# A change to a kernel

A Trainium2 kernel in Tile. Each change is traced through the code before it is run; then its result is given, and at the end why.

## The inputs

From the reference program:

~~~python
D_MODEL = 1024
BATCH = 1
SEQ = 1024
DEPTH = 1
CHUNK = 64
EPS = 1e-6
SSD_WIDTH = D_MODEL
SSD_HEAD_DIM = 64
SSD_HEADS = SSD_WIDTH // SSD_HEAD_DIM
SSD_GROUPS = 2
SSD_STATE = 128
SSD_CONV = 4
SSD_XBC = SSD_WIDTH + 2 * SSD_GROUPS * SSD_STATE
SC_WIDTH = D_MODEL
SC_GROUPS = 16
SC_CONV = 3
MIX_WIDTH = SSD_WIDTH + SC_WIDTH
IN_SIZES = (SSD_WIDTH, SSD_XBC, SSD_HEADS, SC_WIDTH, SC_WIDTH, SC_WIDTH)
IN_COLS = SSD_WIDTH + SSD_XBC + SSD_HEADS + 3 * SC_WIDTH
FFN_HIDDEN = 2816
FFN_CONV = 3
DT_MIN = 0.001
DT_MAX = 0.1
kernel_name = "hybrid_ssd_shortconv_adaln_block"
_first_inputs = setup_inputs
_narrow_inputs = setup_inputs
~~~

The reference program's inputs, by name, type and shape:

~~~text
x: float32 [1, 1024, 1024]
c: float32 [1, 1024]
w_ada: float32 [1, 1024, 6144]
b_ada: float32 [1, 6144]
norm1_w: float32 [1, 1024]
w_in: float32 [1, 1024, 5648]
ssd_conv_w: float32 [1, 4, 1536]
ssd_conv_b: float32 [1, 1536]
dt_bias: float32 [1, 16]
a_log: float32 [1, 16]
d_skip: float32 [1, 16]
ssd_norm_w: float32 [1, 1024]
sc_conv_w: float32 [1, 3, 1024]
sc_norm_w: float32 [1, 1024]
w_out: float32 [1, 2048, 1024]
norm2_w: float32 [1, 1024]
w_up: float32 [1, 1024, 5632]
ffn_conv_w: float32 [1, 3, 5632]
ffn_conv_b: float32 [1, 5632]
w_down: float32 [1, 2816, 1024]
final_norm_w: float32 [1024]
~~~

## The kernel

This version passes the check below. Parts that the changes do not touch are left out, as marked.

~~~python
from contextlib import ExitStack
import numpy as np
import concourse.bass as bass
import concourse.tile as tile
from concourse import mybir
from concourse._compat import with_exitstack
F32 = mybir.dt.float32
F32R = mybir.dt.float32r
I32 = mybir.dt.int32
AF = mybir.ActivationFunctionType
ALU = mybir.AluOpType
P = 128
T = 1024
D = 1024
ND = D // P
NT = T // P
NH = 16
HD = 64
NF = 22
EPS = 1e-6
CH = NT * NH
V_N1, V_CW, V_CB, V_SW, V_SN, V_YN, V_N2 = 0, 8, 56, 68, 92, 100, 108
V_FW, V_FB, V_C, V_BA = 116, 248, 292, 300
NV = 348
C_ID, C_CC, C_IN, C_SU, C_ON, C_SEL, C_SI = 0, 128, 256, 384, 512, 640, 672
NC = 688
@with_exitstack
def block_kernel(ctx: ExitStack, tc: tile.TileContext, x, crow, w_adat, w_m, w_z, w_dt,
                 w_out, w_up, w_down, vecs, rows, fnw, consts, out):
    nc = tc.nc
    PSUM = bass.MemoryType.PSUM
    left, right = "left", "right"
    pc = ctx.enter_context(tc.tile_pool(name="pc", bufs=1, side=left))
    ph = tc.alloc_tile_pool(name="ph", bufs=32, side=left)
    pw = tc.alloc_tile_pool(name="pw", bufs=4, side=left)
    pt = tc.alloc_tile_pool(name="pt", bufs=4, side=left)
    psm = ctx.enter_context(tc.tile_pool(name="psm", bufs=2, side=right))
    pd = ctx.enter_context(tc.tile_pool(name="pd", bufs=1, space=bass.MemoryType.DRAM))
    pg = ctx.enter_context(tc.tile_pool(name="pg", bufs=2, space=PSUM))
    ps = ctx.enter_context(tc.tile_pool(name="ps", bufs=4, space=PSUM))
    uid = [0]
    def nm(s):
        uid[0] += 1
        return f"{s}{uid[0]}"
    def big():
        return pg.tile([P, T], F32, tag="pg", name=nm("pg"))
    def bank():
        return ps.tile([P, 512], F32, tag="ps", name=nm("ps"))
    def hhalf(dt=F32R):
        return ph.tile([P, 512], dt, tag="H", name=nm("H"))
    def hpage():
        return hhalf(), hhalf()
    def small(dt=F32):
        return psm.tile([P, 512], dt, tag="sm", name=nm("sm"))
    def tpage(dt=F32):
        return pt.tile([P, T], dt, tag="T", name=nm("T"))
    def halves(page):
        return page[:, 0:512], page[:, 512:]
    def rawpage():
        return pw.tile([P, 1024], F32, tag="raw", bufs=3, name=nm("raw"))
    vec = pc.tile([P, NV], F32, name="vec")
    cst = pc.tile([P, NC], F32, name="cst")
    rw = pc.tile([P, 3, NH], F32, name="rw")
    ident = cst[:, C_ID:C_ID + P]
    ones = cst[:, C_ON:C_ON + P]
    def col(i):
        return vec[:, i:i + 1]
    def rsqrt(src, n, inv, space=None):
        def t_():
            return space.pop() if space else pc.tile([P, n], F32, tag=f"rs{n}", bufs=8,
                                                     name=nm("rs"))
# ... lines 72 to 86 left out
        return y
    def split(hi, lo, src, scale=None, eng=None):
        if scale is None:
            nc.scalar.activation(hi, src, AF.Copy)
            (eng or nc.vector).tensor_tensor(lo, src, hi.bitcast(F32), op=ALU.subtract)
        else:
            nc.scalar.activation(hi, src, AF.Copy, scale=scale)
            nc.vector.scalar_tensor_tensor(lo, src, scale, hi.bitcast(F32), op0=ALU.mult,
                                           op1=ALU.subtract)
    def mm3(o, ah, al, bh, bl, start, stop):
        nc.tensor.matmul(o, ah, bh, start=start, stop=False)
        nc.tensor.matmul(o, ah, bl, start=False, stop=False)
        nc.tensor.matmul(o, al, bh, start=False, stop=stop)
    def gemm_ct(w, hT, lT):
        o = big()
        wh = w[0].rearrange("p (k c) -> p k c", c=P)
        wl = w[1].rearrange("p (k c) -> p k c", c=P)
        for hf in range(2):
            s = slice(hf * 512, hf * 512 + 512)
            for k in range(ND):
                mm3(o[:, s], wh[:, k, :], wl[:, k, :], hT[k][hf], lT[k][hf],
                    k == 0, k == ND - 1)
        return o
    def load_w(src, fold=None, pool=None):
        raw = rawpage()
        nc.sync.dma_start(raw, src)
        if fold is not None:
            r2 = raw.rearrange("p (k c) -> p k c", c=512)
            nc.vector.tensor_tensor(r2, r2, fold.unsqueeze(1).to_broadcast([P, 2, 512]),
                                    op=ALU.mult)
        pool = pool or pw
        h = pool.tile([P, 1024], F32R, tag="wh", bufs=None if pool is pw else 2, name=nm("wh"))
        l = pool.tile([P, 1024], F32R, tag="wl", bufs=None if pool is pw else 2, name=nm("wl"))
        split(h, l, raw)
        return h, l
    def crow_in(t):
        nc.sync.dma_start(t, crow.partition_broadcast(P))
        nc.scalar.activation(t, t, AF.Silu)
        return t
    def mod_tile(name):
        return pc.tile([P, ND], F32, name=name)
    def mod_sum(t, sec, k, cr, raw=None):
        raw = rawpage() if raw is None else raw
        nc.sync.dma_start(raw, w_adat[sec * ND + k])
        nc.vector.scalar_tensor_tensor(raw, raw, 1.0, cr, op0=ALU.mult, op1=ALU.mult,
                                       accum_out=t[:, k:k + 1])
    def mod_shift(t, k, n, sec):
        b = V_BA + sec * ND + k
        nc.vector.tensor_tensor(t[:, k:k + n], t[:, k:k + n], vec[:, b:b + n], op=ALU.add)
    def mod_scale(t, k, n, sec, nv):
        mod_shift(t, k, n, sec)
        nc.vector.scalar_tensor_tensor(t[:, k:k + n], t[:, k:k + n], 1.0,
                                       vec[:, nv + k:nv + k + n], op0=ALU.add, op1=ALU.mult)
    def gate_out(t, sec):
        mod_shift(t, 0, ND, sec)
        o = bank()
        nc.tensor.transpose(o[:ND, 0:P], t, ident)
        gt = pc.tile([ND, P], F32, tag="gt", name=nm("gt"))
        nc.scalar.activation(gt, o[:ND, 0:P], AF.Copy)
        gd = pd.tile([D], F32, name=nm("gd"))
        nc.sync.dma_start(gd.rearrange("(k p) -> k p", p=P), gt)
        return gd
    px = tc.alloc_tile_pool(name="px", bufs=1, side=right)
    X = px.tile([P, NT, D], F32, name="X")
    a1 = tc.alloc_tile_pool(name="a1", bufs=1, side=left)
    ssq = pc.tile([P, NT], F32, name="ssq")
    A1c, sh1 = mod_tile("A1c"), mod_tile("sh1")
    b1p = mod_tile("b1p")
    def bcpage():
        return a1.tile([P, T], F32, tag="BC", bufs=4, name=nm("bc"))
    def mod1(k):
        mod_sum(A1c, 1, k, cr, bcpage())
        nc.vector.tensor_scalar(A1c[:, k:k + 1], A1c[:, k:k + 1], b1p[:, k:k + 1], col(V_N1 + k),
                                op0=ALU.add, op1=ALU.mult)
        mod_sum(sh1, 0, k, cr, bcpage())
        nc.gpsimd.tensor_tensor(sh1[:, k:k + 1], sh1[:, k:k + 1], col(V_BA + k), op=ALU.add)
    def xload(q):
        for c in range(q * 4, q * 4 + 4):
            nc.sync.dma_start(X[:, c, :], x[c * P:(c + 1) * P, :])
    def xnorm(q):
        for c in range(q * 4, q * 4 + 4):
            junk = a1.tile([P, D], F32, tag="seg", bufs=2, name=nm("junk"))
# ... lines 169 to 183 left out
    nc.sync.dma_start(vec, vecs)
    nc.gpsimd.tensor_scalar(b1p, vec[:, V_BA + ND:V_BA + 2 * ND], 1.0, None, op0=ALU.add)
    xnorm(0)
    mod1(0)
# ... lines 188 to 195 left out
    def gpart(j, k, q):
        s = slice(q * 512, q * 512 + 512)
        ks = slice(k * P, (k + 1) * P)
        mm3(g8[j][:, s], w8[j][0][:, ks], w8[j][1][:, ks], hT[k][q], lT[k][q],
            k == 0, k == ND - 1)
    for k in range(ND):
# ... lines 202 to 204 left out
        for q in range(2):
            s = slice(q * 512, q * 512 + 512)
            o = bank()
            for i in range(4):
                nc.tensor.transpose(o[:, i * P:(i + 1) * P],
# ... lines 210 to 214 left out
        if k == 0:
# ... lines 216 to 218 left out
            wdr = a1.tile([P, ND, NH], F32, tag="cb", bufs=2, name="wdr")
# ... lines 220 to 222 left out
    for k in range(ND):
        for q in range(2):
            gpart(1, k, q)
    odt = [bank(), bank()]
    for k in range(ND):
        for q in range(2):
# ... lines 229 to 233 left out
    px = tc.alloc_tile_pool(name="px2", bufs=4, side=right, reuse_waits="tile")
    def xquarter(dt=F32):
        return px.tile([P, 4, 512], dt, tag="xq", name=nm("xq"))
    xq = [[xquarter(), xquarter()] for g in range(2)]
    def xv(c, g):
        return xq[g][c // 4][:, c % 4, :]
    dts = a1.tile([2 * NH, T], F32, tag="seg", bufs=2, name="dts")
    for hf in range(2):
        nc.vector.tensor_copy(dts[:, hf * 512:hf * 512 + 512], odt[hf][:2 * NH, :])
    o = bank()
    for c in range(NT):
        nc.tensor.matmul(o[:, c * NH:(c + 1) * NH], dts[:, c * P:(c + 1) * P],
                         cst[:2 * NH, C_SI:C_SI + NH], start=True, stop=True)
    def sm(name):
        return pc.tile([P, CH], F32, name=name)
    def hb(a):
        return a.unsqueeze(1).to_broadcast([P, NT, NH])
    def v3(a):
        return a.rearrange("p (c h) -> p c h", h=NH)
    dt, ccv, Ein, Dec, Cd = sm("dt"), sm("ccv"), sm("Ein"), sm("Dec"), sm("Cd")
    aneg = pc.tile([P, NH], F32, name="aneg")
# ... lines 255 to 272 left out
    nc.vector.tensor_tensor(v3(ac), v3(dt), hb(aneg), op=ALU.mult)
    o = bank()
    for i, cc in enumerate((C_CC, C_IN, C_SU, C_ON)):
        nc.tensor.matmul(o[:, i * P:(i + 1) * P], cst[:, cc:cc + P], ac, start=True, stop=True)
    nc.vector.tensor_copy(ccv, o[:, 0:P])
    ncv = sm("ncv")
    nc.vector.tensor_scalar(ncv, o[:, 0:P], -1.0, None, op0=ALU.mult)
    for i, d in ((1, Ein), (2, Dec), (3, Cd)):
        nc.scalar.activation(d, o[:, i * P:(i + 1) * P], AF.Exp)
    o = bank()
    nc.tensor.transpose(o[:, 0:P], ccv, ident)
    nc.scalar.activation(ccT, o[:, 0:P], AF.Copy)
    ccd = pd.tile([CH * P], F32, name="ccd")
    nc.sync.dma_start(ccd.rearrange("(p t) -> p t", t=P), ccT)
    B = [None, None]
    Cm = [None, None]
    def to_time(t, j):
        for q in range(2):
            o = bank()
            for i in range(4):
                c = q * 4 + i
                nc.tensor.transpose(o[:, i * P:(i + 1) * P], t[:, c * P:(c + 1) * P], ident)
            nc.scalar.activation(xq[j // 4][q][:, :, j % 4 * P:(j % 4 + 1) * P],
                                 o.rearrange("p (c d) -> p c d", d=P), AF.Copy)
    late = []
    def flush():
        while late:
            late.pop(0)()
# ... lines 301 to 317 left out
    NQ = NF // 2
    tdn = [[pd.tile([P, T], F32, name=f"tdn{i}{q}") for q in range(2)] for i in range(NQ)]
    def sub(o, i0, i1, eng=None):
        (eng or nc.vector).tensor_tensor(o, i0, i1, op=ALU.subtract)
    def combine(i, src, dst, pages):
        pages0 = pages
        if i % 2 == 0 or pages:
            pages = pages or [a1.tile([P, T], F32, tag="seg", bufs=2, name=nm("cmb")) for q in range(2)]
            (a, c), (b, d) = [halves(t) for t in pages]
            io = [(t, slice(0, T), q) for q, t in enumerate(pages)]
        else:
            a, b, c = [a1.tile([P, 512], F32, tag="st", bufs=3, name=nm("cmb")) for q in range(3)]
            d = a1.tile([P, 512], F32, tag="xd", bufs=1, name=nm("cmb"))
            io = [(t, slice(h * 512, h * 512 + 512), q) for t, h, q in
                  ((a, 0, 0), (b, 0, 1), (d, 1, 1), (c, 1, 0))]
        for t, s, q in io:
            nc.sync.dma_start(t, src[q][:, s])
        eng = nc.gpsimd if pages0 else None
        sub(a, b, a, eng)
        sub(b, d, b)
        sub(d, d, a, eng)
        sub(c, c, d)
        for t, s, q in io:
            nc.sync.dma_start(dst[q][:, s], t)
    tout = [[pd.tile([P, T], F32, name=f"tout{i}{q}") for q in range(2)] for i in range(8)]
    cmb = list(range(NQ + 8))
    tmv = [[pd.tile([P, T], F32, name=f"tmv{k}{q}") for q in range(2)] for k in range(4)]
    def whole(o, k, q):
        nc.vector.tensor_tensor(o, hT[k][q].bitcast(F32), lT[k][q].bitcast(F32), op=ALU.add)
    def combine_h(k):
        a, b = halves(tpage())
        c, d = small(), small()
        whole(a, k, 1)
# ... lines 351 to 359 left out
    def combine_w(i, pages=None):
        w, t = (w_out, tout[i]) if i < 8 else (w_down, tdn[i - 8])
        m = i if i < 8 else i - 8
        combine(i, [w[0, m], w[1, m]], t, pages)
    g1, g2 = mod_tile("g1"), mod_tile("g2")
    NCMB = (1, 1, 2, 1, 2, 1, 2, 1, 2, 1)
    for n, j in enumerate((10, 11, 0, 1, 2, 3, 4, 5, 6, 7)):
        g = gemm_ct(load_w(w_m[j]), hT, lT)
        flush()
        xbc(j, g)
        for i in [cmb.pop(0) for _ in range(NCMB[n])]:
            combine_w(i)
        if n in (1, 3, 5, 7):
            combine_h(n // 2)
    state = [None, None]
    def ssd(c, g):
        cs = slice(c * P, (c + 1) * P)
        xg = xv(c, g)
        i0 = c * NH + g * 8
        seg = a1.tile([P, 8, P], F32, tag="seg", bufs=2, name=nm("seg"))
        nc.sync.dma_start(seg.rearrange("p h t -> p (h t)"),
                          ccd[i0 * P:(i0 + 8) * P].partition_broadcast(P))
        nc.vector.tensor_tensor(seg, seg, ccv[:, i0:i0 + 8].unsqueeze(2).to_broadcast([P, 8, P]),
                                op=ALU.min)
        for h in range(8):
            nc.scalar.activation(seg[:, h, :], seg[:, h, :], AF.Exp,
                                 bias=ncv[:, i0 + h:i0 + h + 1])
        o = bank()
        nc.tensor.matmul(o[:, 0:P], B[g][:, cs], Cm[g][:, cs], start=True, stop=True)
        nc.tensor.transpose(o[:, P:2 * P], B[g][:, cs], ident)
        cb = a1.tile([P, P], F32, tag="cb", bufs=2, name=nm("cb"))
        nc.vector.tensor_tensor(cb, o[:, 0:P], cst[:, C_IN:C_IN + P], op=ALU.mult)
        bt = a1.tile([P, P], F32, tag="bt", bufs=2, name=nm("bt"))
        nc.scalar.activation(bt, o[:, P:2 * P], AF.Copy)
        nc.vector.tensor_tensor(seg, seg, cb.unsqueeze(1).to_broadcast([P, 8, P]),
                                op=ALU.mult)
        def hv(a):
            return a.rearrange("p (h d) -> p h d", d=HD)
        def hc(a):
            return a[:, i0:i0 + 8].unsqueeze(2).to_broadcast([P, 8, HD])
        xd = a1.tile([P, 512], F32, tag="xd", bufs=1, name=nm("xd"))
        nc.vector.tensor_tensor(hv(xd), hv(xg), hc(dt), op=ALU.mult)
        y = bank()
        for h in range(8):
            nc.tensor.matmul(y[:, h * HD:(h + 1) * HD], seg[:, h, :],
                             xd[:, h * HD:(h + 1) * HD], start=True, stop=True)
        nc.gpsimd.tensor_tensor(hv(xg), hv(xg),
                                rw[:, 2, g * 8:g * 8 + 8].unsqueeze(2).to_broadcast(
                                    [P, 8, HD]), op=ALU.mult)
        nc.vector.tensor_tensor(xg, y, xg, op=ALU.add)
        if c > 0:
            yo = bank()
            nc.tensor.matmul(yo, Cm[g][:, cs], state[g], start=True, stop=True)
            tp = small()
            nc.vector.tensor_tensor(hv(tp), hv(yo), hc(Ein), op=ALU.mult)
            nc.vector.tensor_tensor(xg, xg, tp, op=ALU.add)
        if c < NT - 1:
            dx = small()
            nc.gpsimd.tensor_tensor(hv(dx), hv(xd), hc(Dec), op=ALU.mult)
            so = bank()
            nc.tensor.matmul(so, bt, dx, start=True, stop=True)
            ns = a1.tile([P, 512], F32, tag="st", bufs=3, name=nm("st"))
            if c == 0:
                nc.scalar.activation(ns, so, AF.Copy)
            else:
                nc.gpsimd.tensor_tensor(hv(ns), hv(state[g]), hc(Cd), op=ALU.mult)
                nc.vector.tensor_tensor(ns, so, ns, op=ALU.add)
            state[g] = ns
    flush()
    npage = [0]
    cur = [None]
    pv = [None]
    wts = {}
    def w_half():
        if cur[0] is None:
            n = npage[0]
            npage[0] += 1
            pool, nb = (pv[0], 1) if pv[0] and n % 5 == 4 else (pw, None)
            h, l = [pool.tile([P, 1024], F32R, tag=t, bufs=nb, name=nm(t)) for t in ("wh", "wl")]
            cur[0] = (h[:, 512:], l[:, 512:])
            return h[:, 0:512], l[:, 0:512]
        r, cur[0] = cur[0], None
        return r
    def prep(p, srcs, s3_tile, two, sums, early=None):
        rg, rv = rawpage(), rawpage()
        W = wts[p] = {}
        nc.sync.dma_start(rg, srcs[0])
        nc.sync.dma_start(rv, srcs[1])
        a11, a12 = halves(rg)
        a21, a22 = halves(rv)
        s3 = []
        def sp(name, src, eng=early):
            def f():
                W[name] = w_half()
                split(W[name][0], W[name][1], src if src is not None else s3[0], eng=eng)
            return f
        def sub3():
            s3.append(s3_tile())
            sums.tensor_tensor(s3[0], a11, a21, op=ALU.subtract)
        def tt(o, i0, i1, op):
            return lambda: sums.tensor_tensor(o, i0, i1, op=op)
        first = [sp("A11", a11, None)] + ([sp("A12", a12, None)] if two else [])
        rest = [sub3, tt(a21, a21, a22, ALU.add), tt(a11, a21, a11, ALU.subtract),
                sp("S2", a11), sp("S1", a21), sp("S3", None)]
        if not two:
            rest.append(sp("A12", a12))
        rest += [sp("A22", a22), tt(a12, a12, a11, ALU.subtract), sp("S4", a12)]
        if p == ("s", 0):
            rest[5:] = rest[7:] + rest[5:7]
        return first + rest
    spairs = []
    for j in range(0, 8, 2):
        spairs += [(20 + j, 28 + j), (21 + j, 29 + j), (12 + j, 13 + j)]
    NS = len(spairs)
    def prep_s(p):
        return prep(("s", p), [w_m[i] for i in spairs[p]],
                    lambda: psc[0].tile([P, 512], F32, tag="t3", bufs=1, name=nm("s3")), p < 2,
                    nc.gpsimd if p > 3 else nc.vector)
    psc = [None]
    grow = pc.tile([P, D], F32, name="grow")
    yss = pc.tile([P, 2 * NT], F32, name="yss")
    A2c, sh2 = mod_tile("A2c"), mod_tile("sh2")
    ysd = [pd.tile([P, T], F32, name=f"ysd{j}") for j in range(8)]
    OPS = {n: [None] * 4 for n in ("B11", "B21", "T1", "T2", "T3", "T4", "B22")}
    def load_grow(gd):
        nc.sync.dma_start(grow, gd.partition_broadcast(P))
    def ssd_norm(g):
        r = rsqrt(yss[:, g * NT:(g + 1) * NT], NT, 1.0 / 512)
        for c in range(NT):
            nc.vector.tensor_scalar(xv(c, g), xv(c, g), r[:, c:c + 1], None, op0=ALU.mult)
    def ssd_tile(j, t):
        g, js = j // 4, slice(j % 4 * P, (j % 4 + 1) * P)
        for q in range(2):
            o = bank()
            for i in range(4):
                nc.tensor.transpose(o[:, i * P:(i + 1) * P], xv(q * 4 + i, g)[:, js], ident)
            nc.scalar.activation(t[:, q * 512:q * 512 + 512], o, AF.Copy, scale=col(V_YN + j))
        nc.sync.dma_start(ysd[j], t)
    def pair_ops(k, raw, h, l):
        nc.sync.dma_start(raw, tmv[k][0])
        split(h, l, raw)
        for i, n in enumerate(("T2", "T1")):
            OPS[n][k] = h[:, i * 512:i * 512 + 512], l[:, i * 512:i * 512 + 512]
    def quarter_pages():
        t = xquarter(F32R).rearrange("p a b -> p (a b)")
        return t[:, 0:T], t[:, T:]
    for g in range(2):
        wz = [load_w(w_z[g, i]) for i in range(4)]
        for tg in range(4):
            for i in range(2):
                ssd(tg * 2 + i, g)
            os_ = halves(big())
            for k in range(ND):
                wh = wz[k // 2][0][:, (k % 2) * 512:(k % 2) * 512 + 512]
                wl = wz[k // 2][1][:, (k % 2) * 512:(k % 2) * 512 + 512]
# ... lines 515 to 525 left out
            if g == 1:
                if tg == 0:
                    ssd_norm(0)
                if tg in (1, 2):
                    for j in (2 * tg - 2, 2 * tg - 1):
                        ssd_tile(j, rawpage())
            if cmb and tg < 3:
                combine_w(cmb.pop(0), [rawpage(), rawpage()])
            if g == 0 and tg < 2:
                pair_ops(3 * tg, rawpage(), tpage(F32R), tpage(F32R))
            if g == 1 and tg == 2:
                pair_ops(1, rawpage(), *quarter_pages())
                pair_ops(2, rawpage(), *quarter_pages())
                w0 = prep_s(0)
    a1.release()
    psc[0] = tc.alloc_tile_pool(name="psc", bufs=1, side=left, reuse_waits="tile")
    def sc_page(tag, bufs):
        return psc[0].tile([P, T], F32, tag=tag, bufs=bufs, name=nm(tag))
    def add(o, i0, i1):
        nc.vector.tensor_tensor(o, i0, i1, op=ALU.add)
    def prod(o, wname, bname, p, start, stop, ks=range(4)):
        w, b_ = wts[p][wname], OPS[bname]
        for k in ks:
            s = slice(k * P, (k + 1) * P)
            mm3(o, w[0][:, s], w[1][:, s], b_[k][0], b_[k][1], start and k == 0,
                stop and k == 3)
    def prod_to(wname, bname, p):
        o = bank()
        prod(o, wname, bname, p, True, True)
        return o
    nxt = []
    def take(n):
        for _ in range(min(n, len(nxt))):
            nxt.pop(0)()
    for k in range(4):
        OPS["B11"][k] = hT[k][0], lT[k][0]
        OPS["B21"][k] = hT[k + 4][0], lT[k + 4][0]
        OPS["B22"][k] = hT[k + 4][1], lT[k + 4][1]
    std = pd.tile([16, T], F32, name="std")
    rd = pd.tile([16, T], F32, name="rd")
    sel = pc.tile([P, 32], F32R, name="sel")
    nc.vector.tensor_copy(sel, cst[:, C_SEL:C_SEL + 32])
    yd = [pd.tile([P, T], F32, name=f"yd{j}") for j in range(8)]
    def stats(j, q, tile):
        s = slice(q * 512, q * 512 + 512)
        t = []
        def squares():
            sq = psc[0].tile([P, 512], F32, tag="sq", bufs=3, name=nm("sq"))
            nc.scalar.activation(sq, acs[j][:, s], AF.Square)
            t.extend([sq, tile(F32R), tile(F32R)])
            split(t[1], t[2], sq)
        def sums():
            o = bank()
            nc.tensor.matmul(o[:32, :], sel, t[1], start=True, stop=False)
            nc.tensor.matmul(o[:32, :], sel, t[2], start=False, stop=True)
            d = t[0] if tile is small else tile(F32)
            nc.scalar.activation(d[:2, :], o[:2, :], AF.Copy)
            nc.scalar.dma_start(std[2 * j:2 * j + 2, s], d[:2, :])
        return squares, sums
    stq = []
    def stat():
        if stq and stq[0][0] is None:
            stq.pop(0)[1]()
        if stq:
            f = stq[0]
            f[0]()
            stq[0] = (None, f[1])
    def sc_stats(j0, j1, pg_):
        n = (j1 - j0) * 16
        st, *space = [pg_[:n, i * P:(i + 1) * P] for i in range(4)]
        nc.sync.dma_start(st, std[2 * j0:2 * j1].rearrange("g (c t) -> (g c) t", t=P))
        r = rsqrt(st, P, 1.0 / 64, space)
        nc.sync.dma_start(rd[2 * j0:2 * j1].rearrange("g (c t) -> (g c) t", t=P), r)
    def uts(tag):
        return psc[0].tile([P, 512], F32, tag=tag, bufs=1, name=nm(tag))
    acs = {}
    def pair_s(p, g, v):
# ... lines 603 to 612 left out
        for i, f in enumerate((g, v)):
            j = p // 3 * 2 + i
            nc.vector.tensor_tensor(acs[j], f, acs[j], op=ALU.mult)
            nc.sync.dma_start(yd[j], acs[j])
            stq.extend([stats(j, q, small if p < NS - 1 else hhalf) for q in range(2)])
    for tag, n, w in (("ac", 3, T), ("v", 1, T), ("u", 1, 512), ("t3", 1, 512), ("u2", 1, 512),
                      ("u3", 1, 512)):
        psc[0].tile([P, w], F32, tag=tag, bufs=n, name=nm("r"))
    k0, k1 = ("s", 0), ("s", 1)
    with tc.high_priority(offset=100):
        for f in w0:
            f()
        p1 = prod_to("A11", "B11", k0)
        u = uts("u")
        nc.scalar.activation(u, p1, AF.Copy)
        p2 = prod_to("A12", "B21", k0)
        gs = big()
        add(gs[:, 0:512], p2, u)
        p6 = prod_to("S2", "T2", k0)
        u2, u3 = uts("u2"), uts("u3")
# ... lines 633 to 637 left out
        raw = sc_page("ac", 3)
# ... lines 639 to 651 left out
    add(gs[:, 512:], p3, u3)
    nxt = prep_s(1)
    take(2)
    p1 = prod_to("A11", "B11", k1)
    u = uts("u")
    nc.scalar.activation(u, p1, AF.Copy)
    p2 = prod_to("A12", "B21", k1)
    gs1 = big()
    add(gs1[:, 0:512], p2, u)
    for j, t in enumerate(tpages):
        ssd_tile(4 + j, t)
    take(4)
    for k, raw in ((0, traw[2]), (1, traw[3])):
# ... lines 665 to 679 left out
    def mod_half(t, sec, k):
        if k == 0:
            hs[0] = pc.tile([P, 2, ND], F32, tag="hs", bufs=2, name=nm("hs"))
        for q in range(2):
            s, w = slice(q * 512, q * 512 + 512), small()
            nc.sync.dma_start(w, w_adat[sec * ND + k][:, s])
            nc.vector.scalar_tensor_tensor(w, w, 1.0, cr[:, s], op0=ALU.mult, op1=ALU.mult,
                                           accum_out=hs[0][:, q, k:k + 1])
        if k == ND - 1:
            add(t, hs[0][:, 0, :], hs[0][:, 1, :])
    for p in range(1, NS):
        k0 = ("s", p)
        nxt = prep_s(p + 1) if p + 1 < NS else []
        g_, v_ = gs, v
        gs = big() if p > 1 else gs1
        if p > 1:
            p1 = prod_to("A11", "B11", k0)
        pair_s(p - 1, g_, v_)
        if p > 1:
# ... lines 699 to 718 left out
        if p > 1:
            p2 = prod_to("A12", "B21", k0)
            add(gs[:, 0:512], p2, u)
        stat()
        take(2)
# ... lines 724 to 736 left out
        if p == NS - 2:
            sc_stats(0, 6, rawpage())
    pair_s(NS - 1, gs, v)
    mod_scale(A2c, 0, ND, 4, V_N2)
    mod_shift(sh2, 0, ND, 3)
    Y = [None] * 16
    pys = [None]
    def yhalf(dt=F32):
        return pys[0].tile([P, 512], dt, tag="ys", name=nm("ys"))
    for j in range(8):
        Y[j] = [hhalf(F32), hhalf(F32)]
    def ssd_load(q):
        for j in range(8):
            nc.sync.dma_start(Y[j][q], ysd[j][:, q * 512:q * 512 + 512])
    ssd_load(0)
    for f in stq:
        f[0]()
    psc[0].release()
    pys[0] = tc.alloc_tile_pool(name="pys", bufs=16, side=left, reuse_waits="tile")
    for j in range(8):
        Y[8 + j] = [yhalf(), yhalf()]
    def sc_pair(i, q):
        rt, s = halves(tpage()), slice(q * 512, q * 512 + 512)
        for h in range(2):
            j = 2 * i + h
            y = Y[8 + j][q]
            nc.sync.dma_start(y, yd[j][:, s])
            for g in range(2):
                nc.sync.dma_start(rt[h][g * 64:(g + 1) * 64, :],
                                  rd[2 * j + g, s].partition_broadcast(64))
            nc.vector.scalar_tensor_tensor(y, y, col(V_SN + j), rt[h], op0=ALU.mult, op1=ALU.mult)
    def sw_operands(Y, load, eng=None):
        def m1(i):
            return Y(i)[0], load(i, 0, 0), []
        def m2(i):
            gl, gr, vl, vr = Y(i)
            return vl, load(i, 0, 1), [lambda: sub(gl, gl, gr, eng), lambda: add(gr, gr, vr)]
        def m5(i):
            gl, gr, vl, vr = Y(i)
            return gr, load(i, 2, 0), [lambda: sub(gr, vr, gl)]
        def m6(i):
            gl, gr, vl, vr = Y(i)
            return gr, load(i, 3, 1), [lambda: sub(vl, vl, gr, eng)]
        def m3(i):
            return Y(i)[2], load(i, 1, 1), []
        def m7(i):
            return Y(i)[0], load(i, 3, 0), []
        def m4(i):
            return Y(i)[3], load(i, 2, 1), []
        return m1, m2, m5, m6, m3, m7, m4
    def acc_banks():
        return list(halves(big())) + [bank(), bank()]
    def operand(f, i, ring, eng=None):
        h, l = ring()
        a, w, after = f(i)
        split(h[:, 0:512], l[:, 0:512], a)
        split(h[:, 512:], l[:, 512:], w, eng=eng)
        for g in after:
            g()
        return h[:, 0:512], l[:, 0:512], h[:, 512:], l[:, 512:]
    def dmm(o, c, op, start, stop):
        ah, al, bh, bl = op
        cs = slice(c * P, (c + 1) * P)
        mm3(o, ah[:, cs], al[:, cs], bh, bl, start, stop)
    later = []
    def defer(n):
        for _ in range(min(n, len(later))):
            later.pop(0)()
    def product(f, n, ring, o=None, i0=0, i1=None, pops=1, eng=None):
        o = o or acc_banks()
        for i in range(i0, n if i1 is None else i1):
            op = operand(f, i, ring, eng)
            for c in range(4):
                dmm(o[c], c, op, i == 0, i == n - 1)
            defer(pops)
        return o
    nring = [0]
    wq = [None]
    def ring_o():
        n = nring[0]
        nring[0] += 1
        if n % 3 == 0:
            return tpage(F32R), tpage(F32R)
        return [pw.tile([P, T], F32R, tag=t, name=nm(t)) for t in ("wh", "wl")]
    NM2 = 3
    quarters = [(i, 0, 0) for i in range(7)] + [(i, 0, 1) for i in range(NM2)] + [(7, 0, 0)]
    quarters += [(i, 0, 1) for i in range(NM2, 8)]
    for page, half in ((2, 0), (3, 1), (1, 1), (3, 0), (2, 1)):
        quarters += [(i, page, half) for i in range(8)]
    ahead = []
    def fetch():
        if not quarters:
            return
        i, page, half = quarters.pop(0)
        if wq[0] is None:
            t, wq[0] = halves(rawpage())
        else:
            t, wq[0] = wq[0], None
        src = w_out[page, i] if page < 2 else tout[i][page - 2]
        nc.sync.dma_start(t, src[:, half * 512:half * 512 + 512])
        ahead.append(t)
    def load_o(i, page, half):
        fetch()
        return ahead.pop(0)
    def Yo(i):
        return Y[2 * i] + Y[2 * i + 1]
    m1, m2, m5, m6, m3, m7, m4 = sw_operands(Yo, load_o)
    def gate(t, c, hf):
        s = slice(hf * 512, hf * 512 + 512)
        nc.vector.tensor_tensor(t, t, grow[:, s], op=ALU.mult)
        add(xa[c][:, s], xa[c][:, s], t)
    def hset():
        return [hhalf(F32) for c in range(4)]
    for j, f in enumerate(stq):
        later += [f[1]] + [lambda j=j: sc_pair(j, 0)] * (j < 3)
    for _ in range(4):
        fetch()
    later += [lambda: ssd_load(1), lambda: sc_stats(6, 8, pgs)]
    pgs = hhalf(F32)
    o = product(m1, 8, ring_o, i1=7, pops=2, eng=nc.gpsimd)
    later += [lambda: sc_pair(3, 0)] + [lambda i=i: sc_pair(i, 1) for i in range(4)]
    o2 = product(m2, 8, ring_o, i1=NM2, eng=nc.gpsimd)
    op = operand(m1, 7, ring_o)
    for c in range(4):
        dmm(o[c], c, op, False, True)
    px.release()
    pxa = tc.alloc_tile_pool(name="pxa", bufs=1, side=right, reuse_waits="tile")
    xa = [pxa.tile([P, D], F32, name=f"xa{c}") for c in range(NT)]
    later += [lambda c=c: nc.sync.dma_start(xa[c], x[c * P:(c + 1) * P, :]) for c in range(NT)]
    acc = hset()
    for c in range(4):
        nc.scalar.activation(acc[c], o[c], AF.Copy)
    o = product(m2, 8, ring_o, o2, NM2, eng=nc.gpsimd)
    c11 = hset()
    for c in range(4):
        add(c11[c], o[c], acc[c])
    later += [lambda: None] * 2 + [lambda c=c: gate(c11[c], c, 0) for c in range(4)]
    o = product(m5, 8, ring_o)
    u4 = hset()
    for c in range(4):
        nc.scalar.activation(u4[c], o[c], AF.Copy)
    o = product(m6, 8, ring_o)
    for c in range(4):
        add(acc[c], o[c], acc[c])
        add(u4[c], u4[c], acc[c])
    o = product(m3, 8, ring_o)
    c12 = hset()
    for c in range(4):
        add(c12[c], o[c], u4[c])
    x2d = [pd.tile([P, D], F32, name=f"x2d{c}") for c in range(NT)]
    def x_norm(c):
        nc.sync.dma_start(x2d[c], xa[c])
        sq = pc.tile([P, 2], F32, tag="sq1", bufs=4, name=nm("sq1"))
        junk = small()
        for hf in range(2):
            nc.scalar.activation(junk, xa[c][:, hf * 512:hf * 512 + 512], AF.Square,
                                 accum_out=sq[:, hf:hf + 1])
        nc.vector.tensor_tensor(sq[:, 0:1], sq[:, 0:1], sq[:, 1:2], op=ALU.add)
        r = rsqrt(sq[:, 0:1], 1, 1.0 / D)
        xn[c] = xa[0] if c == NT - 1 else xa[c]
        if c < NT - 1:
            nc.scalar.activation(xn[c], xa[c], AF.Copy, scale=r)
        else:
            nc.scalar.activation(xn[c][:, 0:512], xa[c][:, 0:512], AF.Copy, scale=r)
            nc.vector.tensor_scalar(xn[c][:, 512:], xa[c][:, 512:], r, None, op0=ALU.mult)
    def f_tile(q, k):
        o = bank()
        for i in range(4):
            nc.tensor.transpose(o[:, i * P:(i + 1) * P], xn[4 * q + i][:, k * P:(k + 1) * P], ident)
        f = yhalf()
        nc.scalar.activation(f, o, AF.Identity, scale=A2c[:, k:k + 1], bias=sh2[:, k:k + 1])
        return f
    xn = [None] * NT
    f0, f1 = [None] * ND, [None] * ND
    def half0(k):
        f0[k] = f_tile(0, k)
        o = OPS["B11" if k < 4 else "B21"]
        o[k % 4] = hpage()
        split(o[k % 4][0], o[k % 4][1], f0[k])
    for c in range(4):
        later += [lambda c=c: gate(c12[c], c, 1), lambda c=c: x_norm(c)]
    o = product(m7, 8, ring_o)
    for c in range(4):
        add(acc[c], o[c], acc[c])
        add(u4[c], o[c], u4[c])
    later += [lambda k=k: half0(k) for k in range(8)]
    for c in range(4):
        later += [lambda c=c: gate(u4[c], c + 4, 1), lambda c=c: gate(acc[c], c + 4, 0)]
    NL = 4
    o4 = product(m4, 8, ring_o, i1=8 - NL, pops=3)
    ops = [operand(m4, i, ring_o) for i in range(8 - NL, 8)]
    defer(len(later))
    npage[0] = 0
    def prep_u(p):
        def s3_tile():
            if p == 0:
                return s3_first
            return pv[0].tile([P, 512], F32, tag="t3", bufs=1, name=nm("s3"))
        return prep(p, [w_up[2 * p], w_up[2 * p + 1]], s3_tile, p < 2,
                    nc.gpsimd if p > 1 else nc.vector, nc.gpsimd if p == 0 else None)
    w0 = prep_u(0)
    u_first, s3_first = halves(rawpage())
    for f in w0[:5]:
        f()
    w0 = w0[5:]
    for c in range(4):
        for i in range(NL):
            dmm(o4[c], c, ops[i], False, i == NL - 1)
        t = hhalf(F32)
        nc.vector.tensor_tensor(t, o4[c], grow[:, 0:512], op=ALU.mult)
        add(xa[c + 4][:, 0:512], xa[c + 4][:, 0:512], t)
        with tc.high_priority(offset=60):
            x_norm(c + 4)
    load_grow(gd2)
    nput = [0]
    def f1_tiles(k):
        f1[k] = f_tile(1, k)
        f1[k + 4] = f_tile(1, k + 4)
    def put(name, k, src, eng=None):
        n = nput[0]
        nput[0] += 1
        if n < 8:
            d = hpage()
        elif n < 12:
            d = halves(tpage(F32R))
        elif n == 15:
            d = small(F32R), small(F32R)
        else:
            d = yhalf(F32R), yhalf(F32R)
        OPS[name][k] = d
        split(d[0], d[1], src, eng=eng)
    for f in w0:
        f()
    p6, p5 = halves(big())
    G = {0: big()}
    p7 = G[0][:, 0:512]
    p1 = bank()
    prod(p1, "A11", "B11", 0, True, True)
    nc.scalar.activation(u_first, p1, AF.Copy)
    f1_tiles(0)
    f1_tiles(1)
    p2 = bank()
    prod(p2, "A12", "B21", 0, True, True)
    f1_tiles(2)
    f1_tiles(3)
    pxa.release()
    for k in range(4):
        t3 = small()
        with tc.high_priority(offset=60):
            sub(f0[k], f1[k], f0[k])
            sub(t3, f1[k + 4], f1[k])
            sub(f1[k], f1[k + 4], f0[k])
            put("T2", k, f1[k])
            put("T1", k, f0[k])
            put("T3", k, t3)
        prod(p6, "S2", "T2", 0, True, True, [k])
        prod(p5, "S1", "T1", 0, True, True, [k])
        prod(p7, "S3", "T3", 0, True, True, [k])
    for k in range(4):
        sub(f0[k + 4], f0[k + 4], f1[k], nc.gpsimd)
        put("T4", k, f0[k + 4], nc.gpsimd)
        put("B22", k, f1[k + 4], nc.gpsimd)
    pv[0] = tc.alloc_tile_pool(name="pv", bufs=1, side=right, reuse_waits="tile")
    hd = [pd.tile([P, T], F32, name=f"hd{p}") for p in range(NF - 1)]
    def utile(tag):
        return pv[0].tile([P, 512], F32, tag=tag, bufs=1, name=nm(tag))
    cv = {}
    def conv_in(g, j):
        t = pv[0].tile([P, T], F32, tag="cv", bufs=3, name=nm("cv"))
        nc.scalar.activation(t, g, AF.Identity, scale=col(V_FW + 88 + j), bias=col(V_FB + j))
        return t
    def conv_taps(t, g, j):
        for i in (1, 2):
            nc.vector.scalar_tensor_tensor(t[:, i:], g[:, :T - i], col(V_FW + (2 - i) * 44 + j),
                                           t[:, i:], op0=ALU.mult, op1=ALU.add)
    def gate_end(p):
        g = G[p]
        cv[p, 0] = conv_in(g, p)
        take(2)
        conv_taps(cv[p, 0], g, p)
        nc.scalar.activation(cv[p, 0], cv[p, 0], AF.Silu)
    def pair_end(p):
        last = p == NF - 1
        o = hp_tile(p) if last else cv[p, 1]
        nc.vector.tensor_tensor(o, cv[p, 0], cv[p, 1], op=ALU.mult)
        if not last:
            nc.sync.dma_start(hd[p], o)
    def prod1(p):
        p1 = bank()
        prod(p1, "A11", "B11", p, True, True)
        return p1
    def copy1(p1):
        u = utile("u")
        nc.scalar.activation(u, p1, AF.Copy)
        return u
    def prod2(p):
        p2 = bank()
        prod(p2, "A12", "B21", p, True, True)
        return p2
    early_ops = []
    def early_operand(i):
        def load():
            raw = rawpage()
            nc.sync.dma_start(raw[:, 0:512], hd[2 * i][:, 0:512])
            nc.sync.dma_start(raw[:, 512:], w_down[0, i, :, 0:512])
            early_ops.append([raw])
        def sp(j):
            def f():
                h, l = w_half()
                split(h, l, early_ops[i][0][:, j * 512:j * 512 + 512])
                early_ops[i] += [h, l]
            return f
        load()
        return [sp(0), sp(1)]
    u = u_first
    for p in range(NF):
        nxt = prep_u(p + 1) if p + 1 < NF else sum(map(early_operand, range(3)), [])
        if p:
            G[p] = big()
            if p > 1:
                p1 = prod1(p)
            gate_end(p - 1)
            if p > 1:
                u = copy1(p1)
            p6 = bank()
            prod(p6, "S2", "T2", p, True, True)
        u2, u3 = utile("u2"), utile("u3")
        add(u2, p6, u)
        take(3)
        if p:
            pair_end(p - 1)
            take(1)
            p5, p7 = bank(), bank()
            prod(p5, "S1", "T1", p, True, True)
            prod(p7, "S3", "T3", p, True, True)
        v = pv[0].tile([P, T], F32, tag="v", bufs=1, name=nm("v"))
        add(u3, p7, u2)
        add(v[:, 512:], p5, u3)
        add(u2, p5, u2)
        take(2)
        if p > 1:
            p2 = prod2(p)
        add(G[p][:, 0:512], p2, u)
        if p == 0:
            u, p2 = copy1(prod1(1)), prod2(1)
        p4 = bank()
        prod(p4, "A22", "T4", p, True, True)
        add(v[:, 0:512], p4, u3)
        cv[p, 1] = conv_in(v, NF + p)
        take(2)
        conv_taps(cv[p, 1], v, NF + p)
        p3 = bank()
        prod(p3, "S4", "B22", p, True, True)
        add(G[p][:, 512:], p3, u2)
        take(20)
    NE = len(early_ops)
    o = acc_banks()
    for i in range(NE):
        for c in range(4):
            dmm(o[c], c, early_ops[i][1:], i == 0, False)
    pys[0].release()
    pt.release()
    pw.release()
    ph.release()
    pl = ctx.enter_context(tc.tile_pool(name="pl", bufs=1, side=left, reuse_waits="tile"))
    def load_d(i, page, half):
        if first:
            return first.pop()
        t = pl.tile([P, 512], F32, tag="wr", bufs=6, name=nm("wr"))
        src = w_down[page, i] if page < 2 else tdn[i][page - 2]
        nc.sync.dma_start(t, src[:, half * 512:half * 512 + 512])
        return t
    def ring():
        return [pl.tile([P, T], F32R, tag="ring", bufs=12, name=nm("rg")) for i in range(2)]
    hp = {}
    def hp_tile(k):
        hp[k] = pl.tile([P, T], F32, name=f"hp{k}")
        return hp[k]
    def load_hid(k):
        if k < NF - 1:
            nc.sync.dma_start(hp_tile(k), hd[k])
    def L(k):
        return hp[k][:, 0:512]
    def R(k):
        return hp[k][:, 512:]
    first = []
    first.append(load_d(NE, 0, 0))
    acc = [pl.tile([P, 512], F32, name=f"acc{c}") for c in range(4)]
    def Yd(i):
        for k in (2 * i, 2 * i + 1):
            if k not in hp:
                load_hid(k)
        return L(2 * i), R(2 * i), L(2 * i + 1), R(2 * i + 1)
    m1, m2, m5, m6, m3, m7, m4 = sw_operands(Yd, load_d)
    def m1(i):
        load_hid(2 * i)
        return L(2 * i), load_d(i, 0, 0), []
    def gate_t4(i):
        def f():
            t = R(2 * i)
            nc.sync.dma_start(t, tdn[i][0][:, 512:])
            nc.vector.tensor_tensor(t, t, grow[:, 0:512], op=ALU.mult)
        return f
    def m4(i):
        return R(2 * i + 1), R(2 * i), []
    later += [lambda: None] * 4 + [lambda: gate_end(NF - 1), lambda: pair_end(NF - 1)]
    o = product(m1, NQ, ring, o, NE)
    for c in range(4):
        nc.scalar.activation(acc[c], o[c], AF.Copy)
    pv[0].release()
    pr_ = ctx.enter_context(tc.tile_pool(name="pr", bufs=1, side=right, reuse_waits="tile"))
    o = product(m2, NQ, ring)
    def xtile(c, hf):
        t = pr_.tile([P, 512], F32, tag="xt", bufs=2, name=nm("xt"))
        nc.sync.dma_start(t, x2d[c][:, hf * 512:hf * 512 + 512])
        return t
    sq = pc.tile([P, 2, NT], F32, name="sqf")
    def gated(t, c, hf):
        xt = xtile(c, hf)
        nc.vector.tensor_tensor(t, t, grow[:, hf * 512:hf * 512 + 512], op=ALU.mult)
        nc.vector.tensor_tensor(t, t, xt, op=ALU.add)
    def squared(t, c, hf, junk=None):
        junk = small() if junk is None else junk
        nc.scalar.activation(junk, t, AF.Square, accum_out=sq[:, hf, c:c + 1])
        nc.vector.tensor_tensor(t, t, fw[:, hf * 512:hf * 512 + 512], op=ALU.mult)
    res = {}
    def finish(n0, n1):
        n = n1 - n0
        r = pc.tile([P, n], F32, tag=f"rf{n}", bufs=2, name=nm("rf"))
# ... lines 1166 to 1178 left out
    fw = pr_.tile([P, D], F32, name="fw")
    nc.sync.dma_start(fw, fnw.partition_broadcast(P))
    for c in range(4):
        res[c, 0] = pr_.tile([P, 512], F32, name=f"y{c}")
        add(res[c, 0], o[c], acc[c])
    def rest(c):
        def f():
            xt, t = xtile(c + 4, 0), acc[c]
            nc.vector.tensor_tensor(t, t, grow[:, 0:512], op=ALU.mult)
            add(t, t, xt)
        return f
    def done(c, hf):
        def f():
            gated(res[c, hf], c, hf)
            squared(res[c, hf], c, hf)
        return f
    def fin(n0, n1):
        return lambda: finish(n0, n1)
    later += [lambda: None] * 3 + [done(c, 0) for c in range(4)]
    o = product(m5, NQ, ring)
    u4 = [pr_.tile([P, 512], F32, name=f"u4{c}") for c in range(4)]
    for c in range(4):
        nc.scalar.activation(u4[c], o[c], AF.Copy)
    o = product(m6, NQ, ring)
    for c in range(4):
        add(acc[c], o[c], acc[c])
        add(u4[c], u4[c], acc[c])
    later += [gate_t4(i) for i in range(NQ)]
    o = product(m3, NQ, ring)
    for c in range(4):
        t = res[c, 1] = pr_.tile([P, 512], F32, name=f"z{c}")
        add(t, o[c], u4[c])
    later += [done(0, 1), done(1, 1), fin(0, 2), done(2, 1), done(3, 1), fin(2, 4)]
    o = product(m7, NQ, ring)
    for c in range(4):
        add(acc[c], o[c], acc[c])
# ... lines 1215 to 1217 left out
    NL = 5
    o = product(m4, NQ, ring, i1=NQ - NL)
    ops = [operand(m4, i, ring) for i in range(NQ - NL, NQ)]
    defer(len(later))
# ... lines 1222 to 1245 left out
def _cols(a):
    return np.ascontiguousarray(a.reshape(-1, P).T)
def _stationary(w):
    k, n = w.shape
    return np.ascontiguousarray(
        w.reshape(k // P, P, n // P, P).transpose(2, 1, 0, 3).reshape(n // P, P, k))
def _moving(w):
    k, n = w.shape
    return np.ascontiguousarray(
        w.reshape(k // 256, 2, P, 2, 512).transpose(3, 0, 2, 1, 4).reshape(2, k // 256, P, 1024))
def kernel(**inputs):
# ... lines 1257 to 1262 left out
    NFH = w_up.shape[1] // 2
    up = _stationary(w_up)
    arrays = {
# ... lines 1266 to 1271 left out
        "w_out": _moving(a["w_out"][0]),
        "w_up": np.stack([up[:NF], up[NF:]], axis=1).reshape(2 * NF, P, 1024),
        "w_down": _moving(a["w_down"][0]),
        "vecs": np.concatenate(
# ... lines 1276 to 1284 left out
    args = {
        k: nc.dram_tensor("in_" + k, v.shape, mybir.dt.from_np(v.dtype), kind="ExternalInput").ap()
        for k, v in arrays.items()
    }
    out = nc.dram_tensor("out_0", (T, D), F32, kind="ExternalOutput").ap()
# ... lines 1290 to 1294 left out
~~~

## The check

Each version is built for the chip and then run in the instruction-level simulator with its race detector on. The run must end, and the outputs must be finite and agree with the reference within bounds. A version can fail by a data race, a semaphore race, a deadlock, NaN or inf, wrong values, a read of memory that it has not written, or a refusal by the build. The simulator fills memory that was never written with NaN and refuses most reads of bytes that still belong to an earlier tile. Tile gives a tile its slot at its first write; tiles of one tag take their slots in the order in which the code first writes them, while other ready work may be reordered; a deadlock over slots is found when the kernel is built.

## Change 1, to the kernel above

~~~diff
--- before.py
+++ after.py
@@ -434,7 +434,7 @@
         if cur[0] is None:
             n = npage[0]
             npage[0] += 1
-            pool, nb = (pv[0], 1) if pv[0] and n % 5 == 4 else (pw, None)
+            pool, nb = (pv[0], 1) if pv[0] and n % 5 == 0 else (pw, None)
             h, l = [pool.tile([P, 1024], F32R, tag=t, bufs=nb, name=nm(t)) for t in ("wh", "wl")]
             cur[0] = (h[:, 512:], l[:, 512:])
             return h[:, 0:512], l[:, 0:512]
@@ -815,7 +815,7 @@
     def ring_o():
         n = nring[0]
         nring[0] += 1
-        if n % 3 == 0:
+        if n == 0 or n > 15 and n % 3 == 0:
             return tpage(F32R), tpage(F32R)
         return [pw.tile([P, T], F32R, tag=t, name=nm(t)) for t in ("wh", "wl")]
     NM2 = 3
@@ -871,7 +871,7 @@
     for c in range(4):
         add(c11[c], o[c], acc[c])
     later += [lambda: None] * 2 + [lambda c=c: gate(c11[c], c, 0) for c in range(4)]
-    o = product(m5, 8, ring_o)
+    o = product(m5, 8, ring_o, eng=nc.gpsimd)
     u4 = hset()
     for c in range(4):
         nc.scalar.activation(u4[c], o[c], AF.Copy)
@@ -935,7 +935,8 @@
         return prep(p, [w_up[2 * p], w_up[2 * p + 1]], s3_tile, p < 2,
                     nc.gpsimd if p > 1 else nc.vector, nc.gpsimd if p == 0 else None)
     w0 = prep_u(0)
-    u_first, s3_first = halves(rawpage())
+    s3_first = hhalf(F32)
+    u_first = pys[0].tile([P, 512], F32, tag="uf", bufs=1, name="uf")
     for f in w0[:5]:
         f()
     w0 = w0[5:]
@@ -967,6 +968,7 @@
         split(d[0], d[1], src, eng=eng)
     for f in w0:
         f()
+    w1 = prep_u(1)
     p6, p5 = halves(big())
     G = {0: big()}
     p7 = G[0][:, 0:512]
@@ -977,6 +979,12 @@
     f1_tiles(1)
     p2 = bank()
     prod(p2, "A12", "B21", 0, True, True)
+    for f in w1[:2]:
+        f()
+    p1n = bank()
+    prod(p1n, "A11", "B11", 1, True, True)
+    p2n = bank()
+    prod(p2n, "A12", "B21", 1, True, True)
     f1_tiles(2)
     f1_tiles(3)
     pxa.release()
@@ -1050,7 +1058,7 @@
         return [sp(0), sp(1)]
     u = u_first
     for p in range(NF):
-        nxt = prep_u(p + 1) if p + 1 < NF else sum(map(early_operand, range(3)), [])
+        nxt = w1[2:] if p == 0 else prep_u(p + 1) if p + 1 < NF else sum(map(early_operand, range(3)), [])
         if p:
             G[p] = big()
             if p > 1:
@@ -1078,7 +1086,7 @@
             p2 = prod2(p)
         add(G[p][:, 0:512], p2, u)
         if p == 0:
-            u, p2 = copy1(prod1(1)), prod2(1)
+            u, p2 = copy1(p1n), p2n
         p4 = bank()
         prod(p4, "A22", "T4", p, True, True)
         add(v[:, 0:512], p4, u3)
~~~

### Trace

1. Hunks, in order.
- `w_half`: the weight page taken from `pv[0]` (one slot per tag) moves from `n % 5 == 4` to `n % 5 == 0`. Touches tags "wh"/"wl" in `pw` (4 slots) and `pv`.
- `ring_o`: `tpage` pairs (tag "T", 4 slots) only for n = 0 or n > 15 with n % 3 == 0; the rest come from `pw`.
- `product(m5, ...)`: the second `split` subtract goes to GpSimd.
- `u_first` becomes a new tag "uf" in `pys[0]` ([128,512] fp32, 2 KiB per partition); `s3_first` becomes an "H" tile; one "raw" page fewer.
- `w1 = prep_u(1)` is traced early: two "raw" pages and their loads.
- `w1[:2]` (A11, A12 of pair 1) and banks `p1n`, `p2n` (tag "ps", 4 slots) come before `f1_tiles(2)`.
- At p = 0, `nxt = w1[2:]`.
- At p = 0, `u, p2 = copy1(p1n), p2n`.

2. "ps" slots, first writes in code order after `G = {0: big()}`:
- `p1`: read at once by `activation(u_first, p1)`, then free.
- four `f_tile` banks (k = 0, 4, 1, 5): each read by its activation into `yhalf`.
- `p2`: last read is `add(G[p][:, 0:512], p2, u)` at p = 0.
- `p1n`: read by `copy1(p1n)` at p = 0.
- `p2n`: read by `add(G[p][:, 0:512], p2, u)` at p = 1.
- four `f_tile` banks (k = 2, 6, 3, 7).
`p2`, `p1n`, `p2n` hold three slots, so these four tiles pass one by one through the fourth. Each is freed by its own activation, provided a "ys" slot exists; the order of "ys" tiles is unchanged, and `f0[k]` are the same holders as before. `p6, p5, p7` live in "pg", not "ps". No cycle here.

3. Loop, p = 0. `p4 = bank()` follows `copy1(p1n)`. Held: `p2n`; `p2` and `p1n` are freed by reads that need only `p7`, `u3`, `u_first` and the "u" tile in `pv`. `p4` and `p3` take free slots. At p = 1: `p6` (freed by `add(u2, p6, u)`), `p5`, `p7`, plus `p2n`: four live at most, `p3` of p = 0 having been read before. `p2n` is read before `p4` is written. Four slots suffice.

4. The "wh"/"wl" pages. `npage[0] = 0` is reset, and `pv[0]` is None until `pv[0] = tc.alloc_tile_pool(name="pv", ...)`. Is `cur[0]` None at the reset? The `prep_s` pairs request 7 halves each, 12 pairs, 84 halves: even, provided the left-out lines take them all. For p = 0, `two` is true; the halves are requested as A11, A12, S2, S1, S3, A22, S4 (the swap of `rest` applies to key ("s", 0) only).
- n0: A11_0, A12_0 (`w0[:5]` = two splits, `sub3`, two sums)
- n1: S2_0, S1_0
- n2: S3_0, A22_0
- n3: S4_0, A11_1
- n4: A12_1, then S2_1.
In the passing code n4 is requested inside the loop, with `pv[0]` set and 4 % 5 == 4, so it comes from `pv`. Now `w1[:2]` runs before `pv` exists, so n4 is a fifth `pw` page.

5. Can n4 get a `pw` slot? It needs the slot of n0, or of another finished page. n0 is read by `prod(p1, "A11", "B11", 0)` and `prod(p2, "A12", "B21", 0)`, both traced before `w1[:2]` and dependent on nothing later. So n0 is released, n4 is written, `p2n` can run. Live in `pw`: n1, n2, n3, n4.

6. Continuing through the loop. At p = 0, `take(3)` runs `sub3` and two sums; `take(2)` runs S2_1 (second half of n4) and S1_1 (n5, 5 % 5 == 0, from `pv`, first use). Next `take(2)`: S3_1 (n5), A22_1 (n6, `pw`). n1 (S2_0, S1_0) was read in the k loop, so it is free. `take(20)`: S4_1 (n6). Pair 2 (`two` false): S2, S1 in n7; S3, A12 in n8... Check: `first` holds only A11, so A11_2, S2_2 in n7; S1_2, S3_2 in n8; A12_2, A22_2 in n9; S4_2, A11_3 in n10 (`pv`).
At p = 1: `gate_end(0)` takes 2 (A11_2, `sub3`): n7 needs a slot; n2 (A22_0 read by `p4` at p = 0) and n3 (A11_1 read by `p1n` before the loop, S4_0 read at p = 0) are free. `take(3)`: two sums, S2_2. `take(1)`: S1_2 opens n8; live n4 (S2_1 already read by `p6`, free), n6, n7: fine. `take(2)`: S3_2, A12_2 opens n9; live n6, n7, n8, n9: four. Last S4_2 opens n10 in `pv`: n5 read by `p5`, `p7` at p = 1, free. At p = 2: A11_3 in n10; S2_3 opens n11 with n6 free: n7 read by `p1`, `p6`. S1_3 in n11; S3_3 opens n12: live n8 (just read by `p5`, `p7`), n9, n11. A12_3; A22_3 opens n13: live n9 (`p4` traced earlier), n11, n12. Capacity is five pages as before, consumed nearly in order; the phase shift leaves slack at each request.

7. "raw" (3 slots). `prep_u(0)` holds two; all their readers are in `w0`, traced before `prep_u(1)`. The two new loads need one free slot and one released by `w0`. Those splits need pages n1 to n3, hence release of the m4 `ops` pages, read by the `dmm` loop traced earlier. Closed.

8. `ring_o`. Calls: m1 n 0–6, m2 7–9, m1 10, m2 11–15; each operand is consumed by the `dmm` right after it, so four `pw` slots carry n 1–15, and after n 0 "T" is left to `sc_pair`. Total calls 56; the last four `ops` are n 52–55, with 54 from "T", unchanged. Three `pw` pages plus n0 make four live, as before.

9. GpSimd in m5. `eng` serves `split(h[:, 512:], l[:, 512:], w)`: SBUF operands only, F32R output as in the m1 and m2 products. Legal, same arithmetic.

10. `s3_first = hhalf(F32)`. "H" has 32 slots. At `sub3`: `Y[0..7]` 16 halves are last read by m4 (right half of the odd tile) or earlier, `half0` holds 16, `acc`, `c11`, `u4`, `c12` are consumed by `gate` calls drained by `defer(len(later))`. All holders other than the 16 operands are freed by work traced before `sub3`. `s3_first` is read by `sp("S3")` in `w0`, before the 16 `put` halves. Written before read.

11. "uf" adds 2 KiB to `pys`, which stands where `psc` stood: `psc` tags ac 12, v 4, u, t3, u2, u3 8, sq 6 KiB, 30 KiB at least; `pys` grows from 32 to 34 KiB beside `pxa` (32 KiB) or `pv`. The total cannot be formed from the printed lines, so a refusal stays possible. `u_first` is written by the activation from `p1` before `add(u2, p6, u)`.

12. Values. `prod(p1n, "A11", "B11", 1)` uses `wts[1]`, set by `prep_u(1)`, and `OPS["B11"]`, `OPS["B21"]` from `half0`, which `put` never rebinds. The A11_1 split reads `a11` before the sums overwrite it.

13. Weighing. No slot cycle follows in "ps", "wh", "raw" or "H". The riskiest new access is the fifth page n4 in `pw`, closed by `prod(p2, "A12", "B21", 0, True, True)` preceding `w1[:2]`. The open risks are SBUF space for "uf" and a scheduling deadlock with "ps" full. The version is expected to pass.

Verdict before the run: it passes the check (chance of passing: 62 in 100).

### Result

The version passed the check.

## Why change 1 passed

A near version deadlocked:

~~~text
DeadlockException: Deadlock detected!
Tile H1271_7028 (needed by I-7030, InstTensorTensor from kernel.py::91) is waiting for a slot of tag 'H' of pool 'ph' (bufs=32); all of that tag's slots are held by H1142_6494, H1143_6495, H1146_6505, H1147_6506, H1150_6516, H1151_6517, H1156_6546, H1157_6547, H1160_6557, H1161_6558, H1164_6568, H1165_6569, H1171_6599, H1172_6600, H1175_6610, H1176_6611, H1189_6677, H1254_6973, H1255_6974, H1256_6977, H1257_6978, H1258_6981, H1259_6982, H1261_6998, H1262_6999, H1263_7002, H1264_7003, H1265_7006, H1266_7007, H1268_7023, H1269_7024, H1270_7027.
[cut]
~~~

From that version to this one:

~~~diff
--- before.py
+++ after.py
@@ -936,5 +936,6 @@
                     nc.gpsimd if p > 1 else nc.vector, nc.gpsimd if p == 0 else None)
     w0 = prep_u(0)
-    u_first, s3_first = [hhalf(F32) for i in range(2)]
+    s3_first = hhalf(F32)
+    u_first = pys[0].tile([P, 512], F32, tag="uf", bufs=1, name="uf")
     for f in w0[:5]:
         f()
@@ -969,6 +970,4 @@
         f()
     w1 = prep_u(1)
-    for f in w1[:2]:
-        f()
     p6, p5 = halves(big())
     G = {0: big()}
@@ -981,4 +980,6 @@
     p2 = bank()
     prod(p2, "A12", "B21", 0, True, True)
+    for f in w1[:2]:
+        f()
     p1n = bank()
     prod(p1n, "A11", "B11", 1, True, True)
~~~

The tightest place is tag "H", `bufs=32`. `half0` holds 8 `hpage()` pairs, 16 halves, for the whole up-projection loop. `put` with `n < 8` adds 16 more, which fills the tag exactly, so any other "H" tile must be released before the last of those halves is written.

`s3_first = hhalf(F32)` meets this: its one reader, `sp("S3", None)` in `w0`, is traced before the first `put`. `u_first` does not: `add(u2, p6, u)` and `add(G[p][:, 0:512], p2, u)` read it after the `put` loop. The line `pys[0].tile([P, 512], F32, tag="uf", ...)` keeps it out of "H". The original kernel kept both tiles in a `rawpage()`. The repair also moves the two `w1[:2]` calls behind the product into `p2`; they write "wh" and "wl" pages and take no "H" slot.

The near version took both from `hhalf`. Its message lists 32 holders: 16 from H1142 to H1176 (`half0`), 15 from H1254 to H1270 (`put`), and H1189, which is `u_first`: after H1176 the names 1177 to 1188 go to the last five `ring_o` pairs and to the two `rawpage()` calls of `prep_u(0)`. The waiting H1271, needed by the subtract in `split`, is the sixteenth `put` half, the low half of "T1" at k = 2. The message is cut, so the closing edge is not printed: the matmuls that read H1271 write `p5`, which neither reader of `u_first` reads, so what holds those readers back cannot be read off the code.

The count comes from the code; the rule that a tile waits for a free slot of its tag comes from the message. The chip: not run.

The trace in hindsight. Step 10 decided it: "`s3_first` is read by `sp("S3")` in `w0`, before the 16 `put` halves". It did not add 16 + 16 = 32, so it missed that "H" has no spare slot and that tag "uf" is what keeps `u_first` out. Step 13 therefore ranked page n4 riskiest, while the printed deadlock names "H".

Step 6, "leaves slack at each request", is false: opening n9 makes four live pages (n6 to n9) in four `pw` slots, with none spare. The other counts hold.

Step 4's parity of 84 halves rested on left-out lines; step 11's space total could not be formed. The pass settles both doubts of step 13: "uf" fits, and "ps" does not deadlock.

To carry over. When a change moves a tile into a shared tag, add up the long-lived tiles of that tag against `bufs`. If they fill it exactly, check that the newcomer's last read comes before the last of them is first written.
